# Attention value products regrouped from 256-query to 512-query tiles: probability buffers, PE order and `pv_out` waits

A Trainium2 kernel in raw Bass, reviewed for correctness before it was run.

## The reference

~~~python
import math
import jax, jax.numpy as jnp
from jax import lax
import numpy as np
D_MODEL = 1024
BATCH = 1
SEQ = 1024
DEPTH = 2
ATTN_WIDTH = D_MODEL // 2
CONV_CHANNELS = D_MODEL - ATTN_WIDTH
V_HEAD_DIM = 64
N_HEADS = ATTN_WIDTH // V_HEAD_DIM
QK_NOPE_DIM = 64
QK_ROPE_DIM = 32
QK_HEAD_DIM = QK_NOPE_DIM + QK_ROPE_DIM
Q_LORA_RANK = 384
KV_LORA_RANK = 256
CONV_GROUPS = 8
CONV_KERNEL = 3
D_FF = 4 * D_MODEL
PLE_DIM = 256
ROPE_THETA = 10000.0
Q_BLOCK = 128
EPS = 1e-6
IN_SPLITS = (Q_LORA_RANK, KV_LORA_RANK, QK_ROPE_DIM, CONV_CHANNELS, CONV_CHANNELS, CONV_CHANNELS)
IN_WIDTH = sum(IN_SPLITS)
kernel_name = "hybrid_mla_shortconv_sandwich_encoder"
def rms_norm(x, g):
    xf = x.astype(jnp.float32)
    y = xf * lax.rsqrt(jnp.mean(xf * xf, axis=-1, keepdims=True) + EPS)
    return (y * g.astype(jnp.float32)).astype(x.dtype)
def group_rms_norm(x, g, n_groups):
    b, s, w = x.shape
    y = rms_norm(x.reshape(b, s, n_groups, w // n_groups), g.reshape(n_groups, w // n_groups))
    return y.reshape(b, s, w)
def rope_tables(seq):
    inv_freq = 1.0 / (ROPE_THETA ** (jnp.arange(0, QK_ROPE_DIM, 2, dtype=jnp.float32) / QK_ROPE_DIM))
    ang = jnp.arange(seq, dtype=jnp.float32)[:, None] * inv_freq[None, :]
    return jnp.cos(ang), jnp.sin(ang)
def apply_rope(x, cos, sin):
    half = QK_ROPE_DIM // 2
    c = cos.astype(x.dtype)
    s = sin.astype(x.dtype)
    x1, x2 = x[..., :half], x[..., half:]
    return jnp.concatenate([x1 * c - x2 * s, x2 * c + x1 * s], axis=-1)
def latent_attention(q_nope, q_rope, k_nope, k_rope, v):
    b, s, h, _ = q_nope.shape
    nb = s // Q_BLOCK
    qn = q_nope.reshape(b, nb, Q_BLOCK, h, QK_NOPE_DIM).transpose(1, 0, 2, 3, 4)
    qr = q_rope.reshape(b, nb, Q_BLOCK, h, QK_ROPE_DIM).transpose(1, 0, 2, 3, 4)
    scale = 1.0 / math.sqrt(QK_HEAD_DIM)
    def one_block(args):
        qn_b, qr_b = args
        sc = (jnp.einsum('bqhd,bkhd->bhqk', qn_b, k_nope, preferred_element_type=jnp.float32)
              + jnp.einsum('bqhr,bkr->bhqk', qr_b, k_rope, preferred_element_type=jnp.float32))
        w = jax.nn.softmax(sc * scale, axis=-1)
        return jnp.einsum('bhqk,bkhd->bqhd', w.astype(v.dtype), v)
    o = lax.map(one_block, (qn, qr))
    return o.transpose(1, 0, 2, 3, 4).reshape(b, s, h * V_HEAD_DIM)
def short_conv(u, w):
    return lax.conv_general_dilated(
        u, w[:, None, :].astype(u.dtype), window_strides=(1,), padding=((1, 1),),
        dimension_numbers=('NWC', 'WIO', 'NWC'), feature_group_count=u.shape[-1])
def setup_inputs(seed: int = 0) -> dict:
    key = jax.random.key(seed)
    ks = jax.random.split(key, 24)
    f32 = jnp.float32
    def w(k, shape, fan_in):
        return jax.random.normal(k, shape, f32) * (fan_in ** -0.5)
    def gain(k, dim):
        return 1.0 + 0.02 * jax.random.normal(k, (DEPTH, dim), f32)
    return {
        "x": jax.random.normal(ks[0], (BATCH, SEQ, D_MODEL), f32),
        "p": jax.random.normal(ks[1], (DEPTH, BATCH, SEQ, PLE_DIM), f32),
        "g_pre_mix": gain(ks[2], D_MODEL),
        "w_in": w(ks[3], (DEPTH, D_MODEL, IN_WIDTH), D_MODEL),
        "g_q_a": gain(ks[4], Q_LORA_RANK),
        "w_q_b": w(ks[5], (DEPTH, Q_LORA_RANK, N_HEADS * QK_HEAD_DIM), Q_LORA_RANK),
        "g_kv_a": gain(ks[6], KV_LORA_RANK),
        "w_kv_b": w(ks[7], (DEPTH, KV_LORA_RANK, N_HEADS * (QK_NOPE_DIM + V_HEAD_DIM)), KV_LORA_RANK),
        "w_conv": w(ks[8], (DEPTH, CONV_KERNEL, CONV_CHANNELS), CONV_KERNEL),
        "g_attn_out": gain(ks[9], ATTN_WIDTH),
        "g_conv_out": gain(ks[10], CONV_CHANNELS),
        "w_out": w(ks[11], (DEPTH, ATTN_WIDTH + CONV_CHANNELS, D_MODEL), ATTN_WIDTH + CONV_CHANNELS),
        "g_post_mix": gain(ks[12], D_MODEL),
        "g_pre_mlp": gain(ks[13], D_MODEL),
        "w_mlp_up": w(ks[14], (DEPTH, D_MODEL, D_FF), D_MODEL),
        "w_mlp_down": w(ks[15], (DEPTH, D_FF, D_MODEL), D_FF),
        "g_post_mlp": gain(ks[16], D_MODEL),
        "g_pre_ple": gain(ks[17], D_MODEL),
        "w_ple_gate": w(ks[18], (DEPTH, D_MODEL, D_MODEL), D_MODEL),
        "w_ple_proj": w(ks[19], (DEPTH, PLE_DIM, D_MODEL), PLE_DIM),
        "g_post_ple": gain(ks[20], D_MODEL),
    }
def reference(x, p, g_pre_mix, w_in, g_q_a, w_q_b, g_kv_a, w_kv_b, w_conv, g_attn_out,
              g_conv_out, w_out, g_post_mix, g_pre_mlp, w_mlp_up, w_mlp_down, g_post_mlp,
              g_pre_ple, w_ple_gate, w_ple_proj, g_post_ple):
    b, s, _ = x.shape
    cos, sin = rope_tables(s)
    split_at = list(np.cumsum(IN_SPLITS)[:-1])
    for i in range(DEPTH):
        h = rms_norm(x, g_pre_mix[i])
        z = h @ w_in[i]
        z_qa, z_kva, z_kr, gate_b, gate_c, conv_in = jnp.split(z, split_at, axis=-1)
        q = (rms_norm(z_qa, g_q_a[i]) @ w_q_b[i]).reshape(b, s, N_HEADS, QK_HEAD_DIM)
        q_nope = q[..., :QK_NOPE_DIM]
        q_rope = apply_rope(q[..., QK_NOPE_DIM:], cos[:, None, :], sin[:, None, :])
        kv = (rms_norm(z_kva, g_kv_a[i]) @ w_kv_b[i]).reshape(b, s, N_HEADS, QK_NOPE_DIM + V_HEAD_DIM)
        k_nope = kv[..., :QK_NOPE_DIM]
        v = kv[..., QK_NOPE_DIM:]
        k_rope = apply_rope(z_kr, cos, sin)
        attn = latent_attention(q_nope, q_rope, k_nope, k_rope, v)
        conv = gate_b * short_conv(gate_c * conv_in, w_conv[i])
        mix = jnp.concatenate([group_rms_norm(attn, g_attn_out[i], N_HEADS),
                               group_rms_norm(conv, g_conv_out[i], CONV_GROUPS)], axis=-1)
        x = x + rms_norm(mix @ w_out[i], g_post_mix[i])
        hm = rms_norm(x, g_pre_mlp[i])
        f = jnp.square(jax.nn.relu(hm @ w_mlp_up[i])) @ w_mlp_down[i]
        x = x + rms_norm(f, g_post_mlp[i])
        gate = jax.nn.sigmoid(rms_norm(x, g_pre_ple[i]) @ w_ple_gate[i])
        e = p[i] @ w_ple_proj[i]
        x = x + rms_norm(gate * e, g_post_ple[i])
    return x
_drawn_inputs = setup_inputs
def setup_inputs(seed=0):
    import zlib
    import numpy as np
    out = dict(_drawn_inputs(seed))
    spreads = {}
    factors = {'g_q_a': 5.512,
     'g_kv_a': 3.125,
     'g_attn_out': 4.783,
     'g_conv_out': 5.129,
     'g_post_mix': 3.526,
     'g_pre_mlp': 3.687,
     'g_post_mlp': 4.165,
     'g_pre_ple': 8.0,
     'g_post_ple': 4.534}
    for name, (base, spread) in spreads.items():
        noise = np.random.default_rng([zlib.crc32(name.encode()), seed]).standard_normal(out[name].shape)
        drawn = base * np.exp(spread * noise) if base else spread * noise
        out[name] = __import__('jax').numpy.asarray(drawn.astype(out[name].dtype))
    for name, factor in factors.items():
        out[name] = (out[name] * factor).astype(out[name].dtype)
    return out
~~~

## The kernel before

This version passed the check below.

Parts that the change does not touch are left out, as marked.

~~~python
import math
from contextlib import ExitStack
import concourse.bass as bass
import numpy as np
from concourse import mybir
DEPTH, SEQ, D = 2, 1024, 1024
P = 128
HALF = 512
DC = D // P
HEADS, NOPE, ROPE, V_DIM = 8, 64, 32, 64
QK = NOPE + ROPE
Q_RANK, KV_RANK = 384, 256
QC, KVC = Q_RANK // P, KV_RANK // P
CONV = 512
D_FF = 4096
PLE = 256
EPS = 1e-6
UNIT = 1024
SLOTS = 4
RAW = 2
PAIRS = HEADS // 2
IN_UNITS = QC + KVC + 1 + 3 * (CONV // P)
OUT_UNITS = DC
GROUPS = D_FF // (2 * P)
ENDS = 2
BIG = (GROUPS - ENDS) // 2
QUARTERS = DC // 2
MLP_UNITS = 4 * GROUPS
E_UNITS = 2
GATE_UNITS = DC
UNITS = IN_UNITS + OUT_UNITS + MLP_UNITS + E_UNITS + GATE_UNITS
OUT_ROW, MLP_ROW = IN_UNITS, IN_UNITS + OUT_UNITS
E_ROW, GATE_ROW = UNITS - GATE_UNITS - E_UNITS, UNITS - GATE_UNITS
HEAD_UNIT = 5 * P
STAGES = HEADS
STEPS = SEQ // P
ITEMS = D_FF // P
MIX_STORED = 16 * 2 * (CONV // P + 2 * (HEADS - 2))
IN_KIND = ([("q", c) for c in range(QC)] + [("kv", c) for c in range(KVC)]
           + [(k, j) for j in range(3) for k in ("C", "u", "B")] + [("kr", 0), ("C", 3), ("u", 3), ("B", 3)])
IN_SEQ = [0, 1, 2, 3, 4, 5, 6, 7, 0, 1, 2, 3] + list(range(8, IN_UNITS))
OUT_SEQ = list(range(DC)) + [0, 1]
O_AT = len(IN_SEQ)
M_AT = O_AT + len(OUT_SEQ)
U_LEAD, D_LEAD = (M_AT, M_AT + 2), (M_AT + 4, M_AT + 6)
M_BIG = M_AT + 8
UP_LOADS = [[M_BIG if G + j == 0 else M_BIG + 8 * G + (j if j else -4) for j in range(4)] for G in range(BIG)]
QUARTER_LOADS = [[M_BIG + 8 * G + 5 + i for i in range(QUARTERS)] for G in range(BIG)]
U_LAST = ((M_BIG + 8 * BIG - 4, M_BIG + 8 * BIG + 1), (M_BIG + 8 * BIG + 2, M_BIG + 8 * BIG + 3))
D_LAST = (M_BIG + 8 * BIG + 4, M_BIG + 8 * BIG + 6)
PLE_AT = M_BIG + 8 * BIG + 8
QUARTERED = [w for row in QUARTER_LOADS for w in row]
UP_TURN = {w: k for k, w in enumerate([w for row in UP_LOADS for w in row] + [w for row in U_LAST for w in row])}
PLE_SEQ = [("p", 0), ("e", 0), ("p", 1), ("e", 1)] + [("gate", m) for m in range(DC)] + [("gate", m) for m in range(4)]
LOADS = PLE_AT + len(PLE_SEQ)
GATE_AT = PLE_AT + 4
E_OF = [PLE_AT + 1, PLE_AT + 3]
P_OF = [PLE_AT, PLE_AT + 2]
HEAD_SLOT = O_AT % SLOTS
# ... lines 60 to 91 left out
BESIDE = [w for row in D_LAST for w in (row, row + 1)]
PLAIN = [w for w in range(LOADS) if w not in QUARTERED]
TURNS = [(pair, k) for pair in (0, 2) for k in (1, 5, 2, 3, 6, 7, 4)]
PRODUCTS = [(pair + i, k) for pair, k in TURNS for i in range(2)]
MADE = len(PRODUCTS)
RING = 7
USES = {1: [(0, 0, 1), (1, 1, 1)], 2: [(0, 0, 1)], 3: [(0, 1, 1)], 4: [(1, 0, 1)],
        5: [(1, 0, -1), (1, 1, 1)], 6: [(1, 1, 1)], 7: [(0, 1, -1), (1, 1, 1)]}
USED = [(turn, t, far, sign) for turn, (pair, k) in enumerate(TURNS) for t, far, sign in USES[k]]
HIDDEN_ORDER = [(c, k) for c in range(2) for k in (1, 7, 4, 5, 6, 2, 3)]
SUM_ORDER = [(0, 5), (1, 5), (0, 7), (1, 7), (0, 6), (1, 6), (0, 4), (1, 4),
             (2, 5), (3, 5), (2, 7), (3, 7), (2, 6), (3, 6), (2, 4), (3, 4)]
SPILL_BEFORE = [M_AT + 4, M_BIG + 2]
HOME_BEFORE = [D_LAST[0], PLE_AT + 2]
def banks_of(G, turn):
    return (4, 6, 2, 0)[turn % 4]
def uses_until(turn):
    return sum(u[0] <= turn for u in USED)
IN_BLOCKS = [range(a, min(a + SLOTS, O_AT)) for a in range(0, O_AT, SLOTS)]
IN_OUTS = [(w, 0) for w in range(8)] + [(w, 1) for w in range(4, 12)]
IN_OUTS += [(w, t) for b in IN_BLOCKS[3:-1] for t in range(2) for w in b]
IN_OUTS += [(w, t) for w in IN_BLOCKS[-1] for t in range(2)]
OUT_OUTS = [(m, 0) for m in range(4)] + [(2, 1), (3, 1)] + [(m, t) for t in range(2) for m in range(4, 8)] + [(0, 1), (1, 1)]
OUT_UNIT = [O_AT + m for m, t in OUT_OUTS[:14]] + [O_AT + 8, O_AT + 9]
GATE_OUTS = [(m, 0) for m in range(DC)] + [(m, 1) for m in (4, 5, 6, 7, 0, 1, 2, 3)]
GATE_UNIT = [GATE_AT + m for m, t in GATE_OUTS[:12]] + [GATE_AT + DC + m for m, t in GATE_OUTS[12:]]
EMBEDS = [(t, 4 * half + m) for half in range(2) for t in range(2) for m in range(4)]
PLE_OUTS = [("e", n) for n in range(16)] + [("gate", n) for n in range(16)]
MERGED = [(0, 1, 2), (3, 4, 5), (6, 7)]
CHUNKS = CONV // P
FIRST_AT = [0, 2, 4, 6]
WARM = 14
TWO_PASS = 2
TAIL_BANKS = (4, 5, 7, 0, 1, 2)
def taker_of(w):
    kind, j = kind_of(w)
    if kind == "u":
        return "u"
    return "ACT" if kind == "C" or (kind == "B" and j < CHUNKS - 1) else "DVE"
def outputs_of(taker, n):
    return sum(taker_of(w) == taker for w, _ in IN_OUTS[:n])
ACT_OUTS, DVE_OUTS = outputs_of("ACT", len(IN_OUTS)), outputs_of("DVE", len(IN_OUTS))
MULT_AT = [15, 22, 29, 35]
CSTAT_AT = [17, 24, 31]
CY_AT = [18, 25, 32]
CLO_AT = [19, 26, 33]
HEAD_AT = 31
LSQ_AT = [13, 13, 18, 20]
LSTAT_AT = [15, 18, 21, 23]
LF_AT = [16, 19, 22, 24]
LY_AT = [17, 20, 23, 25]
LATENTS = [(c, 0) for c in (3, 4, 0, 1, 2)] + [(c, 1) for c in (3, 4, 2, 0, 1)]
LORA = [range(QC), range(QC, QC + KVC)]
SPLIT_AT = {n: SLOTS + n for n in range(4)}
SPLIT_AT.update({n: n for n in range(8, 16)})
SPLIT_AT.update({20: 16, 21: 17, 22: 18, 23: 19, 28: 20, 29: 21})
IN_BANK = [n if n < 6 else (n - 2) % 4 for n in range(len(IN_OUTS))]
IN_CHUNKS = {0: (0,), 1: (1, 2), 2: (3, 4), 3: (5, 6), 4: (7,)}
def steps(text):
    return [(word.split(".")[0],) + tuple(int(n) for n in word.split(".")[1:]) for word in text.split()]
ATT_PE = steps("""
turn.0.0.0 turn.0.0.1 score.0.2 kv.1.0 score.0.3 turn.0.1.0 turn.0.1.1 pv.-1.3.0 kv.1.1 pv.-1.3.1 turn.0.2.0
turn.0.2.1 score.0.4 pv.0.0.0 turn.0.3.0 turn.0.3.1 score.0.5 pv.0.0.1 var.-1.1 v.1 turn.0.4.0 score.0.6 q.1.0
turn.0.4.1 score.0.7 pv.0.1.0 pv.0.1.1 turn.0.5.0 turn.0.5.1 mix.0.0 q.1.1 turn.0.6.0 turn.0.6.1 mix.0.1
score.1.0 pv.0.2.0 turn.0.7.0 turn.0.7.1 mix.1.0 var.0.0 pv.0.2.1 score.1.1
""")
ATT_ACT = steps("""
high.0.0.0 high.0.0.1 exp.0.1 y.-1.0 v.1.0 k.1.0 last.7.1 exp.0.2 high.0.1.0 high.0.1.1 exp.0.3 v.1.1 k.1.1
out.-1.1 high.0.2.0 high.0.2.1 square.-1.1 sq_high.-1.1 unit.0 last.6.0 high.0.3.0 high.0.3.1 exp.0.4 ln.-1.1
last.7.2 exp.0.5 v_turned.1 high.0.4.0 high.0.4.1 r.-1.1 q.1.0 exp.0.6 y.-1.1 high.0.5.0 high.0.5.1 exp.0.7
out.0.0 high.0.6.0 high.0.6.1 square.0.0 last.7.3 sq_high.0.0 q.1.1 high.0.7.0 high.0.7.1 exp.1.0 ln.0.0 r.0.0
""")
ATT_DVE = steps("""
scale.-1.0 low.0.0.0 low.0.0.1 least.0.2 k.1.0 last.7.1 least.0.3 low.0.1.0 low.0.1.1 y.-1.0 k.1.1 sum.-1.1
low.0.2.0 low.0.2.1 sq_low.-1.1 least.0.4 low.0.3.0 low.0.3.1 den.0.0 least.0.5 unit.0 last.6.0 last.7.2
v_turned.1 least.0.6 q.1.0 low.0.4.0 low.0.4.1 scale.-1.1 least.0.7 q_low.1.0 low.0.5.0 low.0.5.1 q.1.1
sum.0.0 low.0.6.0 low.0.6.1 den.0.1 last.7.3 sq_low.0.0 least.1.0 q_low.1.1 low.0.7.0 low.0.7.1 y.-1.1
least.1.1
""")
MIX_ACT = steps("""
# ... lines 172 to 181 left out
MIX_DVE = steps("""
# ... lines 183 to 193 left out
BIG_ACT = steps("""
# ... lines 195 to 200 left out
BIG_DVE = steps("""
# ... lines 202 to 208 left out
MLP_ACT = steps("""
# ... lines 210 to 230 left out
MLP_DVE = steps("""
# ... lines 232 to 268 left out
def head_steps(h, order):
    for kind, ahead, *more in order:
        if kind == "last":
            if h == ahead:
                yield (kind, h, *more)
        elif kind == "mix":
            if h == HEADS - 1:
                yield (kind, h, ahead, *more)
        elif 0 <= h + ahead < HEADS:
            if not (kind in ("score", "exp", "least") and h + ahead == h + 1 == HEADS):
                yield (kind, h + ahead, *more)
def ending(order):
    late = [e for e in order if e[0] in ("use", "sum_use") and e[1] > DC]
    kept = [e for e in order if e not in late]
    for e in late:
        if e[1] < 2 * DC - 1:
            at = kept.index(("gate" if e[0] == "use" else "y", e[1] + 1)) + 1
        else:
            at = kept.index(("post", 2, 1) if e[0] == "use" else ("add_x", 2, 1, 0))
        kept.insert(at, e)
    return kept
def mlp_order(L, order):
    return order if L + 1 < DEPTH else ending(order)
STATS_AT = {
# ... lines 293 to 316 left out
def needless(L, e):
    if L + 1 < DEPTH:
        return False
    if e in (("post_high", 2, 1), ("post_low", 2, 1), ("pre_high", 2, 0), ("pre_low", 2, 0)):
        return True
    return (e[0] in ("high", "low") and e[1] >= LOADS) or e[0] == "in" or (e[0] in ("chunk", "sum_chunk", "pre") and e[1] == 2)
TWO_PASSES = [("pre", 0, 0), ("post", 0, 1), ("pre", 1, 1), ("pre", 2, 0), ("post", 2, 1)]
def squares_of(L, order):
# ... lines 325 to 328 left out
SQUARES = [(0, "pre", -1, 0, c) for c in range(DC)]
# ... lines 330 to 335 left out
SUMMED = {}
# ... lines 337 to 342 left out
ADDED = [e for e in SQUARES if not is_first(e)]
# ... lines 344 to 346 left out
G_Q, G_KV, G_ATT, G_CONV = 0, 3, 5, 9
G_POST = [13, 29, 45]
G_PRE = [21, 37, 53]
G_TAP = 61
G_FIRST = 73
G_ALL = 81
def encoder(nc, x_in, w_units, w_head, p_in, gains, table, consts, out):
    f32, f32r = mybir.dt.float32, mybir.dt.float32r
    ALU, ACT, AX = mybir.AluOpType, mybir.ActivationFunctionType, mybir.AxisListType
    SCALE = 1.0 / math.sqrt(QK)
    ctx = ExitStack()
    def sb(name, shape, dt, where=ctx):
        return where.enter_context(nc.sbuf_tensor(name, shape, dt))
    def sem(name):
        return ctx.enter_context(nc.semaphore(name))
    def dram(name, shape, dt):
        return nc.dram_tensor(name, shape, dt, kind="Internal").ap()
    def hs(t):
        return slice(t * HALF, (t + 1) * HALF)
    with ctx:
        den = sb("den", [P, 2, STEPS], f32)
# ... lines 368 to 403 left out
        HA, HB = 5, 7
        with ExitStack() as att:
            with ExitStack() as inp:
# ... lines 407 to 411 left out
                with ExitStack() as plain:
                    cvs = sb("cvs", [P, 2, HALF], f32, plain)
                cvs_r = sb("cvs_r", [P, 2, HALF], f32r, inp)
                bb = sb("bb", [P, 2, SEQ], f32, inp)
                with ExitStack() as plain:
                    cvr = sb("cvr", [P, 2, HALF], f32, plain)
                cvr_r = sb("cvr_r", [P, 2, HALF], f32r, inp)
                cyh = sb("cyh", [P, SEQ], f32r, inp)
                cyl = sb("cyl", [P, SEQ], f32r, inp)
                kr = sb("kr", [P, HALF], f32, inp)
            pr = sb("pr", [P, 2, SEQ], f32, att)
            vv = sb("vv", [P, 2, 8, 3 * V_DIM], f32r, att)
            pth = sb("pth", [P, 2, 8, 256], f32r, att)
            ptl = sb("ptl", [P, 2, 8, 256], f32r, att)
            of = sb("of", [P, HALF], f32, att)
            yh = sb("yh", [P, HALF], f32r, att)
            yl = sb("yl", [P, HALF], f32r, att)
            dent = sb("dent", [P, 2, 32], f32, att)
            sb("gap", [P, 64], f32, att)
            kh = sb("kh", [P, 2, SEQ], f32r, att)
            kl = sb("kl", [P, 2, SEQ], f32r, att)
            tab = sb("tab", [P, SEQ], f32, att)
        with ExitStack() as hidden:
            hx = sb("hx", [P, 8, 2, HALF], f32r, hidden)
            sb("far", [P, DC, HALF], f32, hidden)
            hy = sb("hy", [P, 4, 2, HALF], f32r, hidden)
# ... lines 438 to 443 left out
        ps = ctx.enter_context(nc.psum_tensor("ps", [P, 8, HALF], f32))
# ... lines 445 to 535 left out
        t_hi = sem("t_hi")
        t_lo = sem("t_lo")
        pv_out = sem("pv_out")
        o_sq = sem("o_sq")
        o_copy = sem("o_copy")
# ... lines 541 to 585 left out
        NORMS = 3
# ... lines 587 to 590 left out
        UPS, DOWNS, ADDS = 2 * ITEMS, 2 * DC + BIG * MADE, DC + BIG * len(USED)
        WHOLE, SPLIT = 8, len(PLAIN)
        SPLITS = {w: n for n, w in enumerate(PLAIN)}
# ... lines 594 to 604 left out
        def down_at(L, G, n):
            return L * DOWNS + DC + G * MADE + n + 1
        def used_at(L, G, turn):
            return L * ADDS + G * len(USED) + uses_until(turn)
        def hidden_at(L, G, c, k):
# ... lines 610 to 697 left out
        def gate_of(n):
            return (tmp if n >= DC else xacc)[:, :]
        def step(L, h, s):
            return (L * HEADS + h) * STEPS + s
        def square_at(e):
# ... lines 703 to 716 left out
        def _(sp):
            def load(L, w):
# ... lines 719 to 725 left out
                if before in QUARTERED:
                    G = next(g for g in range(BIG) if before in QUARTER_LOADS[g])
# ... lines 728 to 737 left out
            def load_quarter(L, w):
                G = next(g for g in range(BIG) if w in QUARTER_LOADS[g])
# ... lines 740 to 784 left out
            for L in range(DEPTH):
# ... lines 786 to 822 left out
                def store_sums(h, t):
                    O = (L * HEADS + h) * 2 + t
# ... lines 825 to 828 left out
                def load_sums(h, t):
                    O = (L * HEADS + h) * 2 + t
                    sp.wait_ge(den_out, 64 * O + 64)
                    if O:
                        sp.wait_ge(o_ln, O)
                    sp.dma_start(sq[rows(1 - h % 2), 0, :], sums[O:O + 1].partition_broadcast(V_DIM)).then_inc(den_in, 16)
                def load_mix(c, done):
                    sp.dma_start(hh[:, c, :].bitcast(f32), mix_hi[c]).then_inc(done, 16)
# ... lines 837 to 885 left out
        def _(pe):
            def split_product(dst, ah, al, bh, bl, start, stop):
                nc.tensor.matmul(dst, ah, bh, start=start, stop=False)
                nc.tensor.matmul(dst, ah, bl, start=False, stop=False)
# ... lines 890 to 909 left out
            def two_tiles(bank, slot, m, moving_hi, moving_lo, start=True, stop=True):
# ... lines 911 to 914 left out
                return last
            def two_passes(dst, ones, hi, lo):
                nc.tensor.matmul(dst, ones.bitcast(f32r), hi, start=True, stop=False)
                return nc.tensor.matmul(dst, ones.bitcast(f32r), lo, start=False, stop=True)
            def unit_ready(L, w):
                pe.wait_ge(w_lo, unit_split(L, w))
            def pre_stats(L, k, t):
# ... lines 922 to 928 left out
                else:
                    nc.tensor.matmul(ps[:, 7, :], ones, (xacc, tmp)[t][:, :], start=True, stop=True).then_inc(pre_stat, 1)
            def post_stats(L, k, t):
                pe.wait_ge(*sum_at(last_of(L, "post", k, t)))
# ... lines 933 to 938 left out
                else:
                    nc.tensor.matmul(ps[:, 6, :], ones, accy[:, t, :], start=True, stop=True).then_inc(post_stat, 1)
            def stats_at(L, *where):
                for kind, k, t in STATS_AT.get(where, ()):
# ... lines 943 to 948 left out
            for L in range(DEPTH):
                R = pre_at(L, -1)
                def conv_stat(j, t):
# ... lines 952 to 958 left out
                    if j:
                        pe.wait_ge(cv_ln, L * 8 + 2 * j + t - 1)
                    nc.tensor.matmul(ps[:, 4 + t, :], blocks, cvs[:, t, :], start=True, stop=True).then_inc(cv_stat, 1)
                def lora_stat(i):
                    pe.wait_ge(lr_sum_lo, L * 4 + i + 1)
# ... lines 964 to 966 left out
                if L == 0:
                    pe.wait_ge(warm_set, 1)
                    for _ in range(WARM):
                        nc.tensor.matmul(ps[:, 5, :], kl[:, 0, 0:P], kl[:, 0, 0:HALF], start=True, stop=True)
                    first_part(0, range(2))
                    first_part(1, range(2))
# ... lines 973 to 1028 left out
                def values_by_token(h, a, t, bank):
                    pe.wait_ge(v_f, (L * HEADS + h) * 2 + 2)
                    for c in range(STEPS):
                        last = nc.tensor.transpose(ps[:, bank, c * V_DIM:(c + 1) * V_DIM],
                                                   accy[V_DIM:P, c // 4, (c % 4) * P:(c % 4 + 1) * P], cst[V_DIM:P, 0, V_DIM:P])
                    last.then_inc(v_out, 1)
                def scores(h, a, s):
# ... lines 1036 to 1044 left out
                    else:
                        pe.wait_ge(s_exp, step(L, h, s) - 1)
                    tok = slice(s * P, (s + 1) * P)
                    for kb in range(2):
                        last = split_product(ps[:, 2 * (s % 2) + kb, :], hh[:, HA + a, tok], hl[:, HA + a, tok],
                                             kh[:, a, hs(kb)], kl[:, a, hs(kb)], True, True)
                    last.then_inc(s_out, 1)
                def transposes(h, s, b):
                    S = step(L, h, s)
                    pe.wait_ge(s_exp, S + 1)
                    if h or s:
                        pe.wait_ge(t_lo, 2 * S + b - 1)
                    else:
                        pe.wait_ge(cv_ln, L * 8 + 8)
                    if s == 4 and b == 1 and h + 1 < HEADS:
                        pe.wait_ge(v_lo, L * HEADS + h + 2)
                    for c in range(4):
                        last = nc.tensor.transpose(ps[:, 4 + b, c * P:(c + 1) * P],
                                                   pr[:, s % 2, (4 * b + c) * P:(4 * b + c + 1) * P], ident)
                    last.then_inc(t_out, 1)
                def values(h, a, G, part):
                    H = L * HEADS + h
                    if part == 0:
                        pe.wait_ge(t_lo, 2 * step(L, h, 2 * G + 2))
                    if (h, G, part) == (0, 0, 0):
                        pe.wait_ge(v_zero, L + 1)
                    if (G, part) == (0, 0):
                        if h + 1 < HEADS:
                            pe.wait_ge(k_lo, H * 2 + 4)
                            pe.wait_ge(v_f, H * 2 + 4)
                        else:
                            pe.wait_ge(o_ln, H * 2 - 1)
                    if (G, part) == (2, 0):
                        if h + 1 < HEADS:
                            pe.wait_ge(q_f, H * 2 + 4)
                        else:
                            pe.wait_ge(o_ln, H * 2)
                    dst = ps[:, 6 + G // 2, (G % 2) * 256:(G % 2 + 1) * 256]
                    for c in range(4 * part, 4 * part + 4):
                        nc.tensor.matmul(dst, vv[:, a, c, V_DIM:3 * V_DIM], pth[:, G % 2, c, :], start=c == 0, stop=False)
                        last = nc.tensor.matmul(dst, vv[:, a, c, 0:2 * V_DIM], ptl[:, G % 2, c, :], start=False, stop=c == 7)
                    if part == 1:
                        last.then_inc(pv_out, 1)
                def variances(h, a, t):
                    O = (L * HEADS + h) * 2 + t
                    pe.wait_ge(o_sq_lo, O + 1)
                    two_passes(ps[:, 6 + t, :], ones_r[:, 2 + a, :], *square_parts(h)).then_inc(o_var, 1)
                def mix_part(n, order, start, stop):
                    m, t = OUT_OUTS[n]
                    slot = slot_of(OUT_UNIT[n])
                    for i, k in enumerate(order):
                        last = split_product(ps[:, n % 4, :], wh[:, slot, k, :], wl[:, slot, k, :],
                                             hh[:, k, hs(t)], hl[:, k, hs(t)], start and i == 0, stop and i == len(order) - 1)
                    return last
                def mix_first(n, piece):
                    if piece == 0:
                        unit_ready(L, O_AT + n)
                        pe.wait_ge(mix_in, (L + 1) * 160)
                        pe.wait_ge(s_exp, step(L, HEADS - 1, 6 + n // 2) + 1)
                        mix_part(n, (4, 7), True, False)
                    else:
                        mix_part(n, (0, 1, 2), False, False)
                def attend(h):
                    for kind, o, *n in head_steps(h, ATT_PE):
                        a, H = o % 2, L * HEADS + h
                        if kind == "turn":
                            transposes(o, *n)
                        elif kind == "score":
                            scores(o, a, *n)
                        elif kind == "kv":
                            if n[0] == 0:
                                if h:
# ... lines 1117 to 1123 left out
                        elif kind == "v":
                            pe.wait_ge(t_lo, 2 * step(L, h, 3) + 2)
                            values_by_token(o, a, 0, 5)
                        elif kind == "q":
# ... lines 1128 to 1131 left out
                            queries(o, a, n[0], 7)
                        elif kind == "pv":
                            values(o, a, *n)
                        elif kind == "mix":
                            mix_first(*n)
                        elif kind == "var" and (o, n[0]) != (HEADS - 1, 1):
                            variances(o, a, n[0])
                pe.wait_ge(lr_lo, L * 10 + 2)
# ... lines 1140 to 1162 left out
                for n in range(4):
                    mix_part(n, (5, 6), False, False)
                    if n == 0:
                        pe.wait_ge(o_lo, (L + 1) * 2 * HEADS + 1)
                    mix_part(n, (3,), False, True).then_inc(mix_out, 1)
                for n in range(4, len(OUT_OUTS)):
                    if OUT_UNIT[n] not in OUT_UNIT[:n]:
# ... lines 1170 to 1175 left out
                def product(G, n):
# ... lines 1177 to 1179 left out
                    pe.wait_ge(part_lo, made_at(L, G, n))
                    turn = n // 2
                    bank = banks_of(G, turn)
                    if n % 2 == 0:
                        before = max([o for o in range(turn) if banks_of(G, o) == bank], default=None)
                        if before is not None:
                            pe.wait_ge(down_add, used_at(L, G, before))
# ... lines 1187 to 1194 left out
                    for c in range(2):
                        tile = 2 * (r % RING) + c
                        at = (2 + tile // 8, tile % 8)
                        last = split_product(ps[:, bank + n % 2, :], wh[:, at[0], at[1], :], wl[:, at[0], at[1], :],
                                             hidden_part(c, k, 0), hidden_part(c, k, 1), c == 0, c == 1)
                    last.then_inc(down_out, 1)
# ... lines 1201 to 1212 left out
                def one_tile(bank, slot, m, k):
                    tile = 2 * (m % 4) + k
                    return split_product(ps[:, bank, :], wh[:, slot, tile, :], wl[:, slot, tile, :],
                                         gh[:, k, hs(1)], gl[:, k, hs(1)], False, k == 1)
                def two_groups(q, at, bank_free):
                    pe.wait_ge(up_lo, whole_at(L, q, 1))
                    for ms in MERGED:
                        for m in ms:
                            if m % 4 == 0:
                                unit_ready(L, at[0] + m // 4)
                            bank_free(m)
                            last = two_tiles(4 + m - ms[0], slot_of(at[0] + m // 4), m, gh[:, :, hs(0)], gl[:, :, hs(0)], stop=False)
# ... lines 1225 to 1245 left out
                def big_unit(G, j):
                    w = UP_LOADS[G][j]
                    unit_ready(L, w)
                    for t in (1, 0):
                        at = up_at(L, G, j, t)
                        pe.wait_ge(up_v, at - 4)
                        bank = (2 * j + 1 - t) % 4
                        if G and (j == 1 or j == 2):
# ... lines 1254 to 1318 left out
            for c in range(len(TAIL_BANKS)):
                pe.wait_ge(post_mul, post_at(end, 2) * 16 + 8 + c + 1)
                nc.tensor.matmul(ps[:, TAIL_BANKS[c], :], ident, facc[:, 1, c, :], start=False, stop=True).then_inc(tail_sum, 1)
        @block.scalar
        def _(act):
            def table_of_exp_and_ln():
                nc.scalar.add_instruction(mybir.InstLoadActFuncSet(
                    name=nc.get_next_instruction_name(), act_func_set_id=6, ins=[], outs=[],
                    engine=mybir.EngineType.Activation))
            def copy(dst, src, **more):
                return nc.scalar.activation(dst, src, ACT.Copy, **more)
            def split_unit(L, w):
# ... lines 1331 to 1345 left out
                copy(wh[:, slot_of(w), :, :].rearrange("p k m -> p (k m)"), raw_of(L, w)).then_inc(w_hi, 1)
            def split_stage(L, k, dst):
                act.wait_ge(stage_in, (L * STAGES + k) * 16 + 16)
                copy(dst, stage[:, 0:dst.shape[1]]).then_inc(stage_hi, 1)
            taken = []
            def square(e, src):
# ... lines 1352 to 1355 left out
                else:
# ... lines 1357 to 1359 left out
                    dst = sq[:, k % 2, :]
                nc.scalar.activation(dst, src, ACT.Square).then_inc(squared, 1)
            def split_head(L, h, a):
                split_stage(L, h, head_unit(a, 0).rearrange("p k m -> p (k m)"))
            def factor(dst, bank, width, stat, ln, r, count, bias=eps, part=slice(None)):
                act.wait_ge(stat, count)
                more = {} if bias is None else {"bias": bias[:, :]}
                nc.scalar.activation(dst, ps[part, bank, :], ACT.Ln, scale=1.0 / width, **more).then_inc(ln, 1)
                act.wait_ge(ln, count)
                nc.scalar.activation(dst, dst, ACT.Exp, scale=-0.5).then_inc(r, 1)
            def high_of_total(L, kind, k, t):
                group = (L + 1, "pre", -1, t) if (kind, k) == ("pre", 2) else (L, kind, k, t)
# ... lines 1372 to 1418 left out
            for L in range(DEPTH):
# ... lines 1420 to 1495 left out
                def values_by_token(h, a, t, bank):
                    act.wait_ge(v_out, L * HEADS + h + 1)
                    if h > 1:
                        act.wait_ge(pv_out, (L * HEADS + h - 1) * 4)
                    elif h == 0:
                        act.wait_ge(lr_lo, L * 10 + 8)
                    copy(vv[:, a, :, V_DIM:2 * V_DIM],
                         ps[:, bank, :].rearrange("p (c d) -> p c d", c=STEPS)).then_inc(v_hi, 1)
                def exponentials(h, s):
                    S = step(L, h, s)
                    act.wait_ge(s_least, S + 1)
                    if h or s >= 2:
                        act.wait_ge(t_out, 2 * S - 2)
                    if s % 4 == 0 and (L or h >= 2):
                        act.wait_ge(den_sq, (L * HEADS + h - 2) * 2 + s // 4 + 1)
                    nc.scalar.activation(pr[:, s % 2, :], ps[:, 2 * (s % 2):2 * (s % 2) + 2, :].rearrange("p b n -> p (b n)"),
                                         ACT.Exp, bias=nm[:, s % 2:s % 2 + 1], scale=-1.0,
                                         accum_out=den[:, h % 2, s:s + 1]).then_inc(s_exp, 1)
                def high_of_transposed(h, s, b):
                    G = s // 2
                    act.wait_ge(t_out, 2 * step(L, h, s) + b + 1)
                    if (h, s, b) == (0, 0, 0):
                        act.wait_ge(tap, L * 12 + 12)
                    if (h, s, b) == (0, 2, 0):
                        act.wait_ge(mix_stored, L * MIX_STORED + 128)
                    if s % 2 == 0 and b == 0 and (G >= 2 or h):
                        act.wait_ge(pv_out, (L * HEADS + h) * 4 + G - 1)
                    copy(pth[:, G % 2, 4 * b:4 * b + 4, (s % 2) * P:(s % 2 + 1) * P],
                         ps[:, 4 + b, :].rearrange("p (c q) -> p c q", c=4)).then_inc(t_hi, 1)
                def outputs(h, a, t):
                    O = (L * HEADS + h) * 2 + t
                    act.wait_ge(pv_out, 2 * O + 2)
                    if t:
                        act.wait_ge(o_lo, O + 1)
                    elif O >= 2:
                        act.wait_ge(o_lo, O - 1)
                    copy(of[rows(a), :], ps[rows(1 - a), 6 + t, :]).then_inc(o_copy, 1)
                def output_squares(h, a, t):
                    O = (L * HEADS + h) * 2 + t
                    act.wait_ge(o_sum, O + 1)
                    nc.scalar.activation(sq[rows(a), 0, :], of[rows(a), :], ACT.Square).then_inc(o_sq, 1)
                def high_of_squares(h, t):
                    O = (L * HEADS + h) * 2 + t
# ... lines 1539 to 1545 left out
                def output_ln(h, a, t):
                    O = (L * HEADS + h) * 2 + t
                    act.wait_ge(o_var, O + 1)
                    if O:
                        act.wait_ge(o_y, O)
                    nc.scalar.activation(sq[rows(a), 1, :], ps[rows(a), 6 + t, :], ACT.Ln, scale=1.0 / V_DIM).then_inc(o_ln, 1)
                def output_factor(h, a, t):
                    act.wait_ge(o_ln, (L * HEADS + h) * 2 + t + 1)
                    nc.scalar.activation(sq[rows(a), 1, :], sq[rows(a), 1, :], ACT.Exp, scale=-0.5).then_inc(o_r, 1)
                def high_of_output(h, a, t):
                    O = (L * HEADS + h) * 2 + t
# ... lines 1557 to 1751 left out
        def _(dve):
            V = nc.vector
            def low(dst, whole, high):
                return V.tensor_tensor(dst, whole, high.bitcast(f32), ALU.subtract)
            def split_unit(L, w):
# ... lines 1757 to 1764 left out
                low(wl[:, slot_of(w), :, :].rearrange("p k m -> p (k m)"), raw_of(L, w),
                    wh[:, slot_of(w), :, :].rearrange("p k m -> p (k m)")).then_inc(w_lo, 1)
            def split_stage(L, k, dst, high):
                dve.wait_ge(stage_hi, L * STAGES + k + 1)
                low(dst, stage[:, 0:dst.shape[1]], high).then_inc(stage_lo, 1)
            def split_head(L, h, a):
                split_stage(L, h, head_unit(a, 1).rearrange("p k m -> p (k m)"), head_unit(a, 0).rearrange("p k m -> p (k m)"))
# ... lines 1772 to 1781 left out
            def pre_low(L, k, t, c):
                g_at = G_FIRST if L is None else G_PRE[k]
                R = 0 if L is None else pre_at(L, k)
# ... lines 1785 to 1805 left out
            def in_first(L, n):
# ... lines 1807 to 1819 left out
                else:
                    V.tensor_tensor(zr[:, j + (QC if kind == "kv" else 0), hs(t)], src, rpre[:, t, :], ALU.mult).then_inc(in_dve, 1)
            V.memset(eps[:, :], EPS).then_inc(eps_set, 1)
            V.memset(kl[:, 0, 0:HALF].bitcast(f32), 0.0).then_inc(warm_set, 1)
# ... lines 1824 to 1836 left out
            for L in range(DEPTH):
# ... lines 1838 to 1868 left out
                for n in range(8 if L else 0, len(IN_OUTS)):
# ... lines 1870 to 1886 left out
                    src = ps[:, IN_BANK[n], :]
                    if n >= 8 and kind in ("q", "kv"):
                        V.tensor_tensor(zr[:, j + (QC if kind == "kv" else 0), hs(t)], src, rpre[:, t, :], ALU.mult).then_inc(in_dve, 1)
                    if kind == "B" and taker_of(w) == "DVE":
                        V.tensor_tensor(bb[:, j % 2, hs(t)], src, rpre[:, t, :], ALU.mult).then_inc(in_dve, 1)
# ... lines 1892 to 1894 left out
                    if kind == "kr":
                        one, both = slice(NOPE, QK), slice(NOPE, P)
                        if t == 1:
                            dve.wait_ge(kr_lo, L * 4 + 2)
# ... lines 1899 to 1956 left out
                    dve.wait_ge(q_hi, (L * HEADS + h) * 2 + t + 1)
                    low(hl[:, HA + a, hs(t)], (tmp, xacc)[t][:, :], hh[:, HA + a, hs(t)]).then_inc(q_lo, 1)
                def values_by_token(h, a, t, bank):
                    dve.wait_ge(v_hi, L * HEADS + h + 1)
                    low(vv[:, a, :, 2 * V_DIM:3 * V_DIM], ps[:, bank, :].rearrange("p (c d) -> p c d", c=STEPS),
                        vv[:, a, :, V_DIM:2 * V_DIM]).then_inc(v_lo, 1)
                def minima(h, s):
                    S = step(L, h, s)
                    dve.wait_ge(s_out, S + 1)
                    V.tensor_reduce(nm[:, s % 2:s % 2 + 1], ps[:, 2 * (s % 2):2 * (s % 2) + 2, :].rearrange("p b n -> p (b n)"),
                                    AX.X, ALU.min).then_inc(s_least, 1)
                def low_of_transposed(h, s, b):
                    G = s // 2
                    dve.wait_ge(t_hi, 2 * step(L, h, s) + b + 1)
                    at = (slice(None), G % 2, slice(4 * b, 4 * b + 4), slice((s % 2) * P, (s % 2 + 1) * P))
                    V.tensor_tensor(ptl[at], ps[:, 4 + b, :].rearrange("p (c q) -> p c q", c=4),
                                    pth[at].bitcast(f32), ALU.subtract).then_inc(t_lo, 1)
                def turned_sums(h, t):
                    O = (L * HEADS + h) * 2 + t
                    dve.wait_ge(den_sq, O + 1)
                    if O >= 2:
                        dve.wait_ge(den_out, 64 * O - 64)
                    V.transpose(dent[:, t, :], den2[:, t, :]).then_inc(den_flat, 1)
                    dve.wait_ge(den_flat, O + 1)
                    V.tensor_scalar(dent[:, t, :], dent[:, t, :], V_DIM * EPS, None, ALU.mult).then_inc(den_turn, 1)
                def output_sum(h, a, t):
                    dve.wait_ge(o_copy, (L * HEADS + h) * 2 + t + 1)
# ... lines 1984 to 2117 left out
                def big_use(G, u):
                    turn, t, far, sign = USED[u]
                    dve.wait_ge(down_out, down_at(L, G, 2 * turn + 1))
                    before = max([o for o in range(u) if USED[o][1:3] == (t, far) and TURNS[USED[o][0]][0] == TURNS[turn][0]], default=None)
                    if before is not None:
# ... lines 2123 to 2169 left out
        def _(pool):
# ... lines 2171 to 2183 left out
            for L in range(DEPTH):
# ... lines 2185 to 2210 left out
                nc.gpsimd.tensor_tensor(carry[:, :], eps[:, :], eps[:, :], ALU.add)
                nc.gpsimd.memset(vv[:, :, :, 0:V_DIM].bitcast(f32), 0.0).then_inc(v_zero, 1)
                for h in range(HEADS):
                    for t in range(2):
                        O = (L * HEADS + h) * 2 + t
                        pool.wait_ge(s_exp, step(L, h, 4 * t + 3) + 1)
                        if O >= 2:
                            pool.wait_ge(den_turn, O - 1)
# ... lines 2219 to 2249 left out
def kernel(**inputs):
# ... lines 2251 to 2319 left out
    args = [nc.dram_tensor(k, v.shape, mybir.dt.from_np(v.dtype), kind="ExternalInput").ap() for k, v in arrays.items()]
    args.append(nc.dram_tensor("out", [P, DC, SEQ], mybir.dt.float32, kind="ExternalOutput").ap())
# ... lines 2322 to 2326 left out
~~~

## The change

The product of probabilities and values now runs on 512 queries at a time, filling a whole PSUM bank per half sequence, so the same `vv` weights stream twice as many columns per load. `pth` and `ptl` become one `[P, 8, HALF]` buffer each instead of two 256-query buffers. Each half of the key chunks signals `pv_out` separately, so the transposed blocks of the next half sequence can refill chunks 0-3 while PE still reads chunks 4-7. `ATT_PE` is reordered to interleave the two value parts with the transposes that refill their chunks.

~~~diff
--- before.py
+++ after.py
@@ -149,12 +149,12 @@
 IN_CHUNKS = {0: (0,), 1: (1, 2), 2: (3, 4), 3: (5, 6), 4: (7,)}
 def steps(text):
     return [(word.split(".")[0],) + tuple(int(n) for n in word.split(".")[1:]) for word in text.split()]
 ATT_PE = steps("""
-turn.0.0.0 turn.0.0.1 score.0.2 kv.1.0 score.0.3 turn.0.1.0 turn.0.1.1 pv.-1.3.0 kv.1.1 pv.-1.3.1 turn.0.2.0
-turn.0.2.1 score.0.4 pv.0.0.0 turn.0.3.0 turn.0.3.1 score.0.5 pv.0.0.1 var.-1.1 v.1 turn.0.4.0 score.0.6 q.1.0
-turn.0.4.1 score.0.7 pv.0.1.0 pv.0.1.1 turn.0.5.0 turn.0.5.1 mix.0.0 q.1.1 turn.0.6.0 turn.0.6.1 mix.0.1
-score.1.0 pv.0.2.0 turn.0.7.0 turn.0.7.1 mix.1.0 var.0.0 pv.0.2.1 score.1.1
+pv.-1.1.0 turn.0.0.0 pv.-1.1.1 turn.0.0.1 score.0.2 kv.1.0 score.0.3 turn.0.1.0 turn.0.1.1 kv.1.1 turn.0.2.0
+turn.0.2.1 score.0.4 turn.0.3.0 turn.0.3.1 score.0.5 var.-1.1 v.1 pv.0.0.0 turn.0.4.0 pv.0.0.1 turn.0.4.1 score.0.6
+q.1.0 score.0.7 turn.0.5.0 turn.0.5.1 mix.0.0 q.1.1 turn.0.6.0 turn.0.6.1 mix.0.1 score.1.0 turn.0.7.0 turn.0.7.1
+mix.1.0 var.0.0 score.1.1
 """)
 ATT_ACT = steps("""
 high.0.0.0 high.0.0.1 exp.0.1 y.-1.0 v.1.0 k.1.0 last.7.1 exp.0.2 high.0.1.0 high.0.1.1 exp.0.3 v.1.1 k.1.1
 out.-1.1 high.0.2.0 high.0.2.1 square.-1.1 sq_high.-1.1 unit.0 last.6.0 high.0.3.0 high.0.3.1 exp.0.4 ln.-1.1
@@ -420,10 +420,10 @@
                 cyl = sb("cyl", [P, SEQ], f32r, inp)
                 kr = sb("kr", [P, HALF], f32, inp)
             pr = sb("pr", [P, 2, SEQ], f32, att)
             vv = sb("vv", [P, 2, 8, 3 * V_DIM], f32r, att)
-            pth = sb("pth", [P, 2, 8, 256], f32r, att)
-            ptl = sb("ptl", [P, 2, 8, 256], f32r, att)
+            pth = sb("pth", [P, 8, HALF], f32r, att)
+            ptl = sb("ptl", [P, 8, HALF], f32r, att)
             of = sb("of", [P, HALF], f32, att)
             yh = sb("yh", [P, HALF], f32r, att)
             yl = sb("yl", [P, HALF], f32r, att)
             dent = sb("dent", [P, 2, 32], f32, att)
@@ -1061,31 +1061,29 @@
                     for c in range(4):
                         last = nc.tensor.transpose(ps[:, 4 + b, c * P:(c + 1) * P],
                                                    pr[:, s % 2, (4 * b + c) * P:(4 * b + c + 1) * P], ident)
                     last.then_inc(t_out, 1)
-                def values(h, a, G, part):
+                def values(h, a, t, part):
                     H = L * HEADS + h
-                    if part == 0:
-                        pe.wait_ge(t_lo, 2 * step(L, h, 2 * G + 2))
-                    if (h, G, part) == (0, 0, 0):
+                    pe.wait_ge(t_lo, 2 * step(L, h, 4 * t + 3) + part + 1)
+                    if (h, t, part) == (0, 0, 0):
                         pe.wait_ge(v_zero, L + 1)
-                    if (G, part) == (0, 0):
+                    if (t, part) == (0, 0):
                         if h + 1 < HEADS:
                             pe.wait_ge(k_lo, H * 2 + 4)
                             pe.wait_ge(v_f, H * 2 + 4)
                         else:
                             pe.wait_ge(o_ln, H * 2 - 1)
-                    if (G, part) == (2, 0):
+                    if (t, part) == (1, 0):
                         if h + 1 < HEADS:
                             pe.wait_ge(q_f, H * 2 + 4)
                         else:
                             pe.wait_ge(o_ln, H * 2)
-                    dst = ps[:, 6 + G // 2, (G % 2) * 256:(G % 2 + 1) * 256]
+                    dst = ps[:, 6 + t, :]
                     for c in range(4 * part, 4 * part + 4):
-                        nc.tensor.matmul(dst, vv[:, a, c, V_DIM:3 * V_DIM], pth[:, G % 2, c, :], start=c == 0, stop=False)
-                        last = nc.tensor.matmul(dst, vv[:, a, c, 0:2 * V_DIM], ptl[:, G % 2, c, :], start=False, stop=c == 7)
-                    if part == 1:
-                        last.then_inc(pv_out, 1)
+                        nc.tensor.matmul(dst, vv[:, a, c, V_DIM:3 * V_DIM], pth[:, c, :], start=c == 0, stop=False)
+                        last = nc.tensor.matmul(dst, vv[:, a, c, 0:2 * V_DIM], ptl[:, c, :], start=False, stop=c == 7)
+                    last.then_inc(pv_out, 1)
                 def variances(h, a, t):
                     O = (L * HEADS + h) * 2 + t
                     pe.wait_ge(o_sq_lo, O + 1)
                     two_passes(ps[:, 6 + t, :], ones_r[:, 2 + a, :], *square_parts(h)).then_inc(o_var, 1)
@@ -1511,17 +1509,16 @@
                     nc.scalar.activation(pr[:, s % 2, :], ps[:, 2 * (s % 2):2 * (s % 2) + 2, :].rearrange("p b n -> p (b n)"),
                                          ACT.Exp, bias=nm[:, s % 2:s % 2 + 1], scale=-1.0,
                                          accum_out=den[:, h % 2, s:s + 1]).then_inc(s_exp, 1)
                 def high_of_transposed(h, s, b):
-                    G = s // 2
                     act.wait_ge(t_out, 2 * step(L, h, s) + b + 1)
                     if (h, s, b) == (0, 0, 0):
                         act.wait_ge(tap, L * 12 + 12)
                     if (h, s, b) == (0, 2, 0):
                         act.wait_ge(mix_stored, L * MIX_STORED + 128)
-                    if s % 2 == 0 and b == 0 and (G >= 2 or h):
-                        act.wait_ge(pv_out, (L * HEADS + h) * 4 + G - 1)
-                    copy(pth[:, G % 2, 4 * b:4 * b + 4, (s % 2) * P:(s % 2 + 1) * P],
+                    if s % 4 == 0 and (s or h):
+                        act.wait_ge(pv_out, (L * HEADS + h) * 4 + s // 2 - 1 + b)
+                    copy(pth[:, 4 * b:4 * b + 4, (s % 4) * P:(s % 4 + 1) * P],
                          ps[:, 4 + b, :].rearrange("p (c q) -> p c q", c=4)).then_inc(t_hi, 1)
                 def outputs(h, a, t):
                     O = (L * HEADS + h) * 2 + t
                     act.wait_ge(pv_out, 2 * O + 2)
@@ -1965,11 +1962,10 @@
                     dve.wait_ge(s_out, S + 1)
                     V.tensor_reduce(nm[:, s % 2:s % 2 + 1], ps[:, 2 * (s % 2):2 * (s % 2) + 2, :].rearrange("p b n -> p (b n)"),
                                     AX.X, ALU.min).then_inc(s_least, 1)
                 def low_of_transposed(h, s, b):
-                    G = s // 2
                     dve.wait_ge(t_hi, 2 * step(L, h, s) + b + 1)
-                    at = (slice(None), G % 2, slice(4 * b, 4 * b + 4), slice((s % 2) * P, (s % 2 + 1) * P))
+                    at = (slice(None), slice(4 * b, 4 * b + 4), slice((s % 4) * P, (s % 4 + 1) * P))
                     V.tensor_tensor(ptl[at], ps[:, 4 + b, :].rearrange("p (c q) -> p c q", c=4),
                                     pth[at].bitcast(f32), ALU.subtract).then_inc(t_lo, 1)
                 def turned_sums(h, t):
                     O = (L * HEADS + h) * 2 + t
~~~

## The check

The check is the build for the chip, then a run in the instruction-level simulator with its race detector on. The run must end, and the outputs must be finite and agree with the reference within bounds. The ways it can end:

A. it passes
B. a data race: two accesses to the same memory (SBUF, PSUM or DRAM) that nothing orders, a PSUM bank conflict among them
C. a semaphore race: a wait that different increments can meet, or an increment or clear that is not ordered with a wait and can change what the wait sees
D. deadlock or hang: instructions wait on each other for ever, whether the build finds the cycle, the simulator stops, or the run times out
E. NaN or inf turns up in an output or on the way
F. wrong values: finite, but they differ from the reference by more than the check allows
G. a read of memory that was never written or still holds another tile's data, or an access out of bounds
H. the build refuses the kernel: no space, an operand or instruction that the hardware rules do not allow, or a check of the builder such as low-precision accumulation
I. the chip stops the program with an error

## The review, before the run

**`pv_out` counts.** Each head still makes four increments: `values(t, part)` leaves the count at 4H + 2t + part + 1.
- `outputs` waits for `2 * O + 2` = 4H + 2t + 2, which is both parts of t.
- ACT's `values_by_token` waits for a whole number of heads.
- `high_of_transposed` waits for `s // 2 - 1 + b`. At s=4 that is 4H+1 and 4H+2; at s=0 it is 4H-1 and 4H. These are exactly the reads of chunks 4b..4b+3 by part b.
- `ptl` is covered through `t_hi`. Steps 1-3 and 5-7 follow in program order.

**`t_lo` waits.** Part p waits for `2 * step(L, h, 4 * t + 3) + part + 1`, which is the low of (4t+3, p). Since lows alternate b=0, b=1, all four steps of that chunk half are present.

**Deadlock.**
- `pv.0.0.0` needs low.0.3.0, which precedes `v_turned.1` and `least.0.6` on DVE.
- `turn.0.4.1` needs `v_lo`, from `v.1` earlier on PE.
- `high.0.0.1` needs `pv.-1.1.1`, which needs only the previous head's low.0.7.1 and the preceding `turn.0.0.0`.
- `score.0.6`, `q.1.0` and `score.0.7` need exp.0.4, ln.-1.1 and exp.0.5, all earlier on ACT.
- No cycle found. Head 7's last product appears to come from an extra `attend(HEADS)`; the exclusion `(o, n[0]) != (HEADS - 1, 1)` only makes sense with one.

**PSUM.** `ps[:, 6 + t, :]` is 512 fp32, one bank, as the PSUM page of the Trainium skill allows. `start=c == 0` opens the group once, and bank 4 transposes between the parts leave banks 6 and 7 alone. The `k_lo`, `v_f`, `q_f` and `o_ln` waits still precede part 0. Safe.

**Shapes and numerics.** Both buffers remain 16 KiB per partition. Operand order and chunk accumulation are unchanged. Safe.

**SBUF shared with the input phase: least trusted.** `pr`, `vv`, `pth` and `ptl` are allocated after `inp` closes, so they lie over `cvs`, `bb`, `cvr` and `cyh`. Offsets in `att` are `pr` 0-8 KiB, `vv` 8-20, `pth` 20-36, `ptl` 36-52.

Two special waits guard the first use by head 0: `tap` at (0,0,0), and `if (h, s, b) == (0, 2, 0): act.wait_ge(mix_stored, L * MIX_STORED + 128)`. The value 128 is 8 DMAs of 16: the hi and lo stores of four convolution chunks, which read `cyh` and `cyl`.

In the old layout step 2 was the first write with `G % 2 == 1`, the upper 8 KiB of `pth` (28-36) and of `ptl` (44-52). The guard sat exactly there.

In the new layout the upper 8 KiB is chunks 4-7, first written at (0,0,1). That is two steps before the unchanged guard.

The hidden lines leave the exact offset open. If 20 KiB of `zr` and 8 KiB more precede `cvs`, then `cyh` and `cyl` fill 44-52, the upper half of `ptl`. The `lr_lo` wait of 8 before writing `vv` over `zr` chunks 2-4 fits `zr` lying first. A few KiB more still leaves `cyh` partly there. If `inp` starts with 12 KiB, they fill the upper half of `pth`. Every placement that explains the guard at step 2 is hit at step 0.

Nothing else visible orders this. `turn.0.0` waits for `cv_ln`, which precedes the last chunk's y and its store. Reuse of the single `cyh`/`cyl` pair needs only the first three chunks' stores. The DMA page of the Trainium skill says only the full completion count shows that a transfer is done. So `low_of_transposed(0,0,1)`, or the matching ACT copy, can overwrite `cyh`/`cyl` before SP's stores of the convolution chunks are known complete, in either layer. Moving the guard to (0,0,1) would restore the order.

Chances: A 10%, B 79%, C 1%, D 3%, E 1%, F 2%, G 1%, H 2%, I 1%.

Forecast: B

## The result

The version failed with a data race.

~~~text
RaceCondition: Single-core race (core 0)
READ(cv) without proper synchronization with prior op WRITE(pth) which is Activation instruction #157, but this READ is only synchronized with Activation instructions through #154.
Prior Instruction I-16198 : ACT Activation wait:S[t_out]>=2 out=[dt.float32r@pth_set+2048:[[4096, 128], [512, 4], [1, 128]]] in=[dt.float32@ps_set+2560:[[4096, 128], [1, 512]], 0, 1, 0] func=ActivationFunctionType.Copy  update:S[t_hi]++1
Current Instruction I-16203 : ACT Activation wait:S[cv_y]>=7 out=[dt.float32r@cyh_set:[[1024, 128], [1, 512]]] in=[dt.float32@cv_set:[[1024, 128], [1, 512]], 0, 1, 0] func=ActivationFunctionType.Copy  update:S[cv_hi]++1
~~~

## The repair

A later version passed the same check. Against the failing version:

~~~diff
--- before.py
+++ after.py
@@ -415,20 +415,20 @@
                 bb = sb("bb", [P, 2, SEQ], f32, inp)
                 with ExitStack() as plain:
                     cvr = sb("cvr", [P, 2, HALF], f32, plain)
                 cvr_r = sb("cvr_r", [P, 2, HALF], f32r, inp)
                 cyh = sb("cyh", [P, SEQ], f32r, inp)
                 cyl = sb("cyl", [P, SEQ], f32r, inp)
                 kr = sb("kr", [P, HALF], f32, inp)
             pr = sb("pr", [P, 2, SEQ], f32, att)
             vv = sb("vv", [P, 2, 8, 3 * V_DIM], f32r, att)
-            pth = sb("pth", [P, 8, HALF], f32r, att)
-            ptl = sb("ptl", [P, 8, HALF], f32r, att)
+            pth = sb("pth", [P, 2, 8, 256], f32r, att)
+            ptl = sb("ptl", [P, 2, 8, 256], f32r, att)
             of = sb("of", [P, HALF], f32, att)
             yh = sb("yh", [P, HALF], f32r, att)
             yl = sb("yl", [P, HALF], f32r, att)
             dent = sb("dent", [P, 2, 32], f32, att)
             sb("gap", [P, 64], f32, att)
             kh = sb("kh", [P, 2, SEQ], f32r, att)
             kl = sb("kl", [P, 2, SEQ], f32r, att)
             tab = sb("tab", [P, SEQ], f32, att)
         with ExitStack() as hidden:
@@ -1072,22 +1072,22 @@
                             pe.wait_ge(k_lo, H * 2 + 4)
                             pe.wait_ge(v_f, H * 2 + 4)
                         else:
                             pe.wait_ge(o_ln, H * 2 - 1)
                     if (t, part) == (1, 0):
                         if h + 1 < HEADS:
                             pe.wait_ge(q_f, H * 2 + 4)
                         else:
                             pe.wait_ge(o_ln, H * 2)
-                    dst = ps[:, 6 + t, :]
+                    dst = ps[:, 6 + t, :].rearrange("p (g n) -> p g n", g=2)
                     for c in range(4 * part, 4 * part + 4):
-                        nc.tensor.matmul(dst, vv[:, a, c, V_DIM:3 * V_DIM], pth[:, c, :], start=c == 0, stop=False)
-                        last = nc.tensor.matmul(dst, vv[:, a, c, 0:2 * V_DIM], ptl[:, c, :], start=False, stop=c == 7)
+                        nc.tensor.matmul(dst, vv[:, a, c, V_DIM:3 * V_DIM], pth[:, :, c, :], start=c == 0, stop=False)
+                        last = nc.tensor.matmul(dst, vv[:, a, c, 0:2 * V_DIM], ptl[:, :, c, :], start=False, stop=c == 7)
                     last.then_inc(pv_out, 1)
                 def variances(h, a, t):
                     O = (L * HEADS + h) * 2 + t
                     pe.wait_ge(o_sq_lo, O + 1)
                     two_passes(ps[:, 6 + t, :], ones_r[:, 2 + a, :], *square_parts(h)).then_inc(o_var, 1)
                 def mix_part(n, order, start, stop):
                     m, t = OUT_OUTS[n]
                     slot = slot_of(OUT_UNIT[n])
                     for i, k in enumerate(order):
@@ -1504,26 +1504,27 @@
                     act.wait_ge(s_least, S + 1)
                     if h or s >= 2:
                         act.wait_ge(t_out, 2 * S - 2)
                     if s % 4 == 0 and (L or h >= 2):
                         act.wait_ge(den_sq, (L * HEADS + h - 2) * 2 + s // 4 + 1)
                     nc.scalar.activation(pr[:, s % 2, :], ps[:, 2 * (s % 2):2 * (s % 2) + 2, :].rearrange("p b n -> p (b n)"),
                                          ACT.Exp, bias=nm[:, s % 2:s % 2 + 1], scale=-1.0,
                                          accum_out=den[:, h % 2, s:s + 1]).then_inc(s_exp, 1)
                 def high_of_transposed(h, s, b):
+                    G = s // 2
                     act.wait_ge(t_out, 2 * step(L, h, s) + b + 1)
                     if (h, s, b) == (0, 0, 0):
                         act.wait_ge(tap, L * 12 + 12)
                     if (h, s, b) == (0, 2, 0):
                         act.wait_ge(mix_stored, L * MIX_STORED + 128)
                     if s % 4 == 0 and (s or h):
                         act.wait_ge(pv_out, (L * HEADS + h) * 4 + s // 2 - 1 + b)
-                    copy(pth[:, 4 * b:4 * b + 4, (s % 4) * P:(s % 4 + 1) * P],
+                    copy(pth[:, G % 2, 4 * b:4 * b + 4, (s % 2) * P:(s % 2 + 1) * P],
                          ps[:, 4 + b, :].rearrange("p (c q) -> p c q", c=4)).then_inc(t_hi, 1)
                 def outputs(h, a, t):
                     O = (L * HEADS + h) * 2 + t
                     act.wait_ge(pv_out, 2 * O + 2)
                     if t:
                         act.wait_ge(o_lo, O + 1)
                     elif O >= 2:
                         act.wait_ge(o_lo, O - 1)
                     copy(of[rows(a), :], ps[rows(1 - a), 6 + t, :]).then_inc(o_copy, 1)
@@ -1957,20 +1958,21 @@
                     dve.wait_ge(v_hi, L * HEADS + h + 1)
                     low(vv[:, a, :, 2 * V_DIM:3 * V_DIM], ps[:, bank, :].rearrange("p (c d) -> p c d", c=STEPS),
                         vv[:, a, :, V_DIM:2 * V_DIM]).then_inc(v_lo, 1)
                 def minima(h, s):
                     S = step(L, h, s)
                     dve.wait_ge(s_out, S + 1)
                     V.tensor_reduce(nm[:, s % 2:s % 2 + 1], ps[:, 2 * (s % 2):2 * (s % 2) + 2, :].rearrange("p b n -> p (b n)"),
                                     AX.X, ALU.min).then_inc(s_least, 1)
                 def low_of_transposed(h, s, b):
+                    G = s // 2
                     dve.wait_ge(t_hi, 2 * step(L, h, s) + b + 1)
-                    at = (slice(None), slice(4 * b, 4 * b + 4), slice((s % 4) * P, (s % 4 + 1) * P))
+                    at = (slice(None), G % 2, slice(4 * b, 4 * b + 4), slice((s % 2) * P, (s % 2 + 1) * P))
                     V.tensor_tensor(ptl[at], ps[:, 4 + b, :].rearrange("p (c q) -> p c q", c=4),
                                     pth[at].bitcast(f32), ALU.subtract).then_inc(t_lo, 1)
                 def turned_sums(h, t):
                     O = (L * HEADS + h) * 2 + t
                     dve.wait_ge(den_sq, O + 1)
                     if O >= 2:
                         dve.wait_ge(den_out, 64 * O - 64)
                     V.transpose(dent[:, t, :], den2[:, t, :]).then_inc(den_flat, 1)
                     dve.wait_ge(den_flat, O + 1)
~~~

## Which parts matter

Each of these was run through the same check:

- only the part of the repair at lines 424 to 425 (from `pth = sb("pth", [P, 8, HALF], f32r, att)`) of the failing version: was refused by the build ("AssertionError: matmul output free dimension mismatch: expected 2048 (rhs free dimension), but got 512 /   line 885, in encoder: @block.tensor /   line 1153, in _: attend(h)")
- only the part of the repair at lines 1081 to 1084 (from `dst = ps[:, 6 + t, :]`) of the failing version: was refused by the build ("IndexError: too many indices for AP: access pattern is 3-dimensional, but 4 were indexed /   line 885, in encoder: @block.tensor /   line 1153, in _: attend(h)")
- only the part of the repair at lines 1966 to 1967 (from `dve.wait_ge(t_hi, 2 * step(L, h, s) + b + 1)`) of the failing version: was refused by the build ("IndexError: too many indices for AP: access pattern is 3-dimensional, but 4 were indexed /   line 1748, in encoder: @block.vector /   line 2041, in _: attend(h)")
- the repair without its part at lines 424 to 425 (from `pth = sb("pth", [P, 8, HALF], f32r, att)`) of the failing version: was refused by the build ("IndexError: too many indices for AP: access pattern is 3-dimensional, but 4 were indexed /   line 885, in encoder: @block.tensor /   line 1153, in _: attend(h)")
- the repair without its part at lines 1081 to 1084 (from `dst = ps[:, 6 + t, :]`) of the failing version: was refused by the build ("AssertionError: matmul output free dimension mismatch: expected 2048 (rhs free dimension), but got 512 /   line 885, in encoder: @block.tensor /   line 1153, in _: attend(h)")
- the repair without its part at lines 1520 to 1520 (from `copy(pth[:, 4 * b:4 * b + 4, (s % 4) * P:(s % 4 + 1) * P],`) of the failing version: was refused by the build ("IndexError: slice (Some(0), Some(4), None) for dimension 1 is out of range [0, 2] for [128, 2, 8, 256] /   line 1320, in encoder: @block.scalar /   line 1618, in _: attend(h)")

## Why

**The fault.** The new layout `pth = sb("pth", [P, 8, HALF], f32r, att)` changes which bytes of `pth` are written first. The alias guard in `high_of_transposed` stayed at `(h, s, b) == (0, 2, 0)`.

`pth` is allocated in `att` after `inp` has closed, so it shares SBUF with the input phase's tensors. The message shows that one of these is `cv`. Its allocation is among the lines left out.

**The arithmetic.** The prior instruction waits for `t_out` >= 2. With `2 * step(L, h, s) + b + 1` that is L=0, h=0, s=0, b=1. Its output starts at element 2048 of `pth`, with four runs of 128 stepping by 512. These are chunks 4-7 of step 0, elements 2048 to 3711, in the upper 8 KiB of the buffer.

In the old layout the same step wrote from 1024, stepping by 256, up to 1919. Steps 0 and 1 stayed in the lower 2048 elements. Step 2 was the first write into the upper half, and the `mix_stored` guard of 128 stood there.

**The order of events.** Both instructions in the message are on ACT, and the `pth` write comes first. The later one copies the first 512 elements of `cv` into `cyh` after `cv_y` >= 7. If `cv_y` counts eight a layer, as `cv_ln` does, that is the first half of convolution chunk 3.

The semaphores the read has waited on cover ACT only through #154, and the write is #157. So no semaphore wait orders the write before this read.

More than a missing wait is involved. `pth` must hold these values until part 1 of the head's first product, which waits for step 3. `cv` must hold chunk 3 until the later copy. Both contents are live at once in the same bytes.

`turn.0.0` waits for `s_exp` of its own step and for `cv_ln` at `L * 8 + 8`. The second covers the logarithms, not the chunk's y or the copies of it.

**The repair.** It restores `[P, 2, 8, 256]` for `pth` and `ptl`, with the old write indices in ACT and DVE. Step 0 again ends at 1919, and the upper half is first written at step 2, behind the unchanged guard. This cures the fault: the early write no longer touches the shared bytes. No wait was added to quiet the detector.

The 512-query product survives. PE now reads `pth[:, :, c, :]`, two runs of 256, and `dst` is viewed as `p g n` to match.

The new `ATT_PE` order, the per-part `pv_out` increments, the `t_lo` waits and the refill wait `s // 2 - 1 + b` are the same in the passing version, so they are not the fault.

**The runs of parts.** Every partial repair that was run was refused by the build for an index or shape mismatch. They show that declaration and uses must change together. They do not show which part alone removes the race.

**Not settled.** The runs do not show the exact address of `cv`, whether `ptl` also met a live tensor, whether `cyh` or `cyl` would be hit too, or what values the failing version would produce. Restoring `pth` alone and keeping the new `ptl` was not run.

## On a chip

It would probably do harm on a chip: if the chunk's y is already in `cv`, the `pth` write replaces it before the copy to `cyh`, and if y lands later it overwrites probabilities that PE still needs, so values go wrong either way. This rests on the code, on the message's order of the two ACT instructions, and on the reading that `cv_y` marks DVE's write of y into `cv`, a line left out.

## The review in hindsight

The forecast was right. The deciding step was comparing the layouts by bytes: "In the new layout the upper 8 KiB is chunks 4-7, first written at (0,0,1). That is two steps before the unchanged guard." That is the very write in the message.

The victim was named differently. The review expected SP's stores to be reading `cyh`/`cyl`; the detector reported ACT's own read of `cv`. The declaration of `cv` is left out, so this could not be pinned down.

One claim was not checked: "Moving the guard to (0,0,1) would restore the order." The guard waits for 8 stores, which the review itself counted as the hi and lo of all four chunks. By the message, ACT copies `cv` into `cyh` for chunk 3 after the copy at (0,0,1). A wait there would hold ACT for stores that depend on a later ACT instruction, so it should hang (not run). The ACT order for that stretch is left out, but the review had noted that chunk 3's y was still to come. The direction that passed the check was to move the bytes back, as the repair does.

## What to carry to other kernels

When a buffer is re-laid out at the same size, recompute which bytes each early write touches. A guard tied to a step number may have protected a byte range that the new layout reaches sooner. Before moving such a guard earlier, check that its engine does not itself still have to issue work that the wait depends on. An access pattern can keep a wider matmul while the buffer keeps its old write order: the passing version reads two runs of 256 instead of one of 512.
